# A change to a kernel

A Trainium2 kernel in raw Bass. Each change is traced through the code before it is run; then its result is given, and at the end why.

## The inputs

From the reference program:

~~~python
D_MODEL = 1024
BATCH = 1
SEQ = 256
DEPTH = 2
HEAD_DIM = 64
N_HEADS = D_MODEL // HEAD_DIM
D_FF = 4 * D_MODEL
DECAY_LORA = 64
AAA_LORA = 64
GATE_LORA = 160
N_SHIFT_MIX = 6
BLOCK_Q = 128
N_A_LAYERS = DEPTH // 2
N_B_LAYERS = DEPTH - N_A_LAYERS
NORM_EPS = 1e-6
GN_EPS = 64e-5
N_MIXERS = 2
NEG = -1e30
D_FF_2 = 4 * D_MODEL
RET_HEADS = 4
RET_DK = D_MODEL // RET_HEADS
RET_DV = 2 * RET_DK
RET_CHUNK = 128
RET_THETA = 10000.0
RET_IN = 2 * RET_HEADS * RET_DK + 2 * RET_HEADS * RET_DV
MOBA_HEADS = 8
MOBA_DH = D_MODEL // MOBA_HEADS
MOBA_BLOCK = 256
MOBA_TOPK = 3
MOBA_QCHUNK = 8
ROPE_THETA = 500000.0
ROPE_DIM = MOBA_DH // 4
MOBA_IN = 3 * MOBA_HEADS * MOBA_DH
_drawn_inputs = setup_inputs
def setup_inputs(seed=0):
    out = dict(first_inputs(seed))
    for name, value in second_inputs(seed + 1).items():
        if name != "x":
            out[name + "_2"] = value
    return out
def setup_inputs(seed=0):
    import zlib
    import numpy as np
    out = dict(_drawn_inputs(seed))
    spreads = {}
    factors = {'rwkv_w1': 8.0,
     'rwkv_w2': 8.0,
     'rwkv_a0': 2.977,
     'rwkv_a1': 3.052,
     'rwkv_a2': 3.171,
     'rwkv_k_k': 4.025,
     'rwkv_lnx_w': 2.787,
     'rwkv_lnx_b': 5.155,
     'kv_norm_g': 2.99,
     'k_norm_g': 5.84,
     'attn_norm_g': 5.918,
     'q_norm_g': 6.089,
     'ln_mlp_post_1_2': 2.787,
     'ln_mix_post_1_2': 2.904}
    for name, (base, spread) in spreads.items():
        noise = np.random.default_rng([zlib.crc32(name.encode()), seed]).standard_normal(out[name].shape)
        drawn = base * np.exp(spread * noise) if base else spread * noise
        out[name] = __import__('jax').numpy.asarray(drawn.astype(out[name].dtype))
    for name, factor in factors.items():
        out[name] = (out[name] * factor).astype(out[name].dtype)
    return out
~~~

## The kernel

This version passes the check below. Parts that the changes do not touch are left out, as marked.

~~~python
from contextlib import ExitStack
import numpy as np
import concourse.bass as bass
from concourse import mybir
F32 = mybir.dt.float32
F32R = mybir.dt.float32r
ACT = mybir.ActivationFunctionType
ALU = mybir.AluOpType
AXX = mybir.AxisListType.X
P = 128
D = 1024
T = 256
FF = 4096
MT = T // P
KT = D // P
RAW_RING, SPLIT_RING = 4, 2
UK, UN = 4, 512
# ... lines 18 to 123 left out
def build(nc, a, out):
    with ExitStack() as ctx:
        def sb(name, shape, dt=F32):
            return ctx.enter_context(nc.sbuf_tensor(name, shape, dt))
        def sem(name):
            return ctx.enter_context(nc.semaphore(name))
        X = sb("X", [P, MT, D])
        raw = sb("raw", [P, RAW_RING, UK, UN])
        whi = sb("whi", [P, SPLIT_RING, UK, UN], F32R)
        wlo = sb("wlo", [P, SPLIT_RING, UK, UN], F32R)
# ... lines 134 to 145 left out
        psum = [ctx.enter_context(nc.psum_tensor(f"bank{i}", [P, 512], F32)) for i in range(8)]
# ... lines 147 to 154 left out
        def gain(name, k):
            i = VECS.index(name)
# ... lines 157 to 159 left out
        norm_ss = small[:, 18:22].rearrange("p (m n) -> p m n", m=2)
        norm_ms, norm_rstd = small[:, 2:4], small[:, 4:6]
        norm_sd = small[:, 6:8]
        post_ss = small[:, 8:12].rearrange("p (m n) -> p m n", m=2)
        post_ms, post_sd, post_rstd = small[:, 12:14], small[:, 14:16], small[:, 16:18]
        eps_col = small[:, 22:23]
        norm_v, norm_w = small[:, 24:26], small[:, 26:28]
        bonus = small[:, 32:64]
        state_scale = small[:, 64:72]
# ... lines 169 to 174 stand in the diff
        XM = [at(6144, KT, T), at(4096, KT, T)]
        XA = at(14592, KT, T)
        w1s, a1s, g1s = at(8192, KT, LORA), at(8704, KT, LORA), at(9216, KT, GATE)
        w2s, a2s, g2a, g2b = at(10496, D), at(11520, D), at(12544, D), at(13568, D)
        QUARTER = GATE - P
        rT, kT, V, G = at(14592, KT, T), at(16640, KT, T), at(18688, MT, D), at(20736, MT, D)
        tw, ta, sga, sgb = at(22784, T), at(23040, T), at(23296, T), at(23552, T)
# ... lines 182 to 189 left out
        Y = at(0, MT, D)
# ... lines 191 to 193 left out
        M2 = [at(14592, 4, 3, P), raw[:, 2].rearrange("p k n -> p (k n)")[:, UN:4 * UN].rearrange(
            "p (h b t) -> p h b t", h=4, b=3)]
        KB = at(9264, 4, P)
        W = at(9264, D)
# ... lines 198 to 202 left out
        BONUS = raw[:, 2].rearrange("p k (a t) -> p (k a) t", a=2)
        YQS = [raw[:, 2, 0], raw[:, 2, 0]] + [at(10496, UN)] * 2
        LNROW = raw[:, 3].rearrange("p (i k) n -> p i (k n)", i=2)
        ones, mids = at(24064, P), small[:, 104:120].unsqueeze(2)
        SPREAD = at(23040, KT, P)
        fK, fKP, fV, fQ = at(0, KT, T), at(8240, NH, T), at(12336, MT, D), at(14384, KT, T)
# ... lines 209 to 213 left out
        fO, fCAUSAL = at(22192, MT, D), at(7200, 384)
        rDEC, rCOS, rSIN = at(0, RET_H, T), at(1024, T), at(1280, T)
        rQ, rK = at(1536, RET_H, 2, T), at(7168, RET_H, 2, T)
        rV, rG = at(9216, MT, 2 * D), at(13312, MT, 2 * D)
        rA, rB = [at(17408 + 512 * i, 2, T) for i in range(2)], [at(18432 + 512 * i, 2, T) for i in range(2)]
        rPT = [at(o, 384) for o in (19456, 19840, 17408, 17792)]
        RET_BANK = [4, 6, 4, 6]
        POST = at(20224, 2, D)
        PTMP = at(22272, 2, MT, UN)
        mQ, mCOS, mSIN, mSWAP, mCAUSAL = at(0, KT, T), at(2048, T), at(2304, T), at(2560, ROPE), at(2592, 384)
        mTMP, mTMP2 = at(2976, 2, T), at(3488, 2, T)
        mK, mV = at(7168, KT, T), at(9216, MT, D)
        mRB = at(4000, T)
# ... lines 227 to 232 stand in the diff
        x_in = [sem(f"x_in{i}") for i in range(4)]
        ident_in, const_in, vecs_in, lora_in = sem("ident_in"), sem("const_in"), sem("vecs_in"), sem("lora_in")
        lnrow_in, fox_in, ret_in, moba_in = sem("lnrow_in"), sem("fox_in"), sem("ret_in"), sem("moba_in")
        post_in, out_done = sem("post_in"), sem("out_done")
        ss_done, ms_done, sd_done, rstd_done, xn_ready = (sem(n) for n in (
            "ss_done", "ms_done", "sd_done", "rstd_done", "xn_ready"))
        xn_act = sem("xn_act")
        turned, turned_hi, turned_lo, hT_ready = sem("turned"), sem("turned_hi"), sem("turned_lo"), sem("hT_ready")
        residual, eps_ready = sem("residual"), sem("eps_ready")
        row_ready, half_done = sem("row_ready"), sem("half_done")
        pss_done, pms_done, psd_done, ptmp_done = (sem(n) for n in (
            "pss_done", "pms_done", "psd_done", "ptmp_done"))
        up_done, up_low, up_sum, square_done, h_hi, h_lo = (sem(n) for n in (
            "up_done", "up_low", "up_sum", "square_done", "h_hi", "h_lo"))
        dve_step, pool_step = sem("dve_step"), sem("pool_step")
        first_mixed, first_hi, first_lo, mixed, mix_hi, mix_lo, lora1, lora1_act, lora2, lora2_read = (sem(n) for n in (
            "first_mixed", "first_hi", "first_lo", "mixed", "mix_hi", "mix_lo", "lora1", "lora1_act", "lora2", "lora2_read"))
        lw_ready, centred, exps_ready, sq_ready, sums_ready, sums_ms, sums_sd, rn_ready, rn_spread, spread_read = (
            sem(n) for n in ("lw_ready", "centred", "exps_ready", "sq_ready", "sums_ready", "sums_ms", "sums_sd",
                             "rn_ready", "rn_spread", "spread_read"))
        bonus_prod, bonus_sum, bonus_read, prepared, rho_ready, scale_ready = (sem(n) for n in (
            "bonus_prod", "bonus_sum", "bonus_read", "prepared", "rho_ready", "scale_ready"))
        pair_prod, pair_masked, half_prod, half_ready, inv_prod, inv_doubled, step_prod, doubled = (sem(n) for n in (
            "pair_prod", "pair_masked", "half_prod", "half_ready", "inv_prod", "inv_doubled", "step_prod", "doubled"))
        first_masked, level_masked, bonus_copied, bonus_turned = (sem(n) for n in (
            "first_masked", "level_masked", "bonus_copied", "bonus_turned"))
        beta_prod, beta_ready, turn_prod, ti_ready, tt_ready, corner_prod, corner_ready, p1_prod, p1_ready, \
            t12_prod, t12_ready, t22_ready = (sem(n) for n in (
                "beta_prod", "beta_ready", "turn_prod", "ti_ready", "tt_ready", "corner_prod",
                "corner_ready", "p1_prod", "p1_ready", "t12_prod", "t12_ready", "t22_ready"))
        rhs_prod, rhs_ready, sa_prod, sa_ready, y_prod, y_ready, keys_turned, keys_ready, state_prod, \
            state_ready = (sem(n) for n in (
                "rhs_prod", "rhs_ready", "sa_prod", "sa_ready", "y_prod", "y_ready",
                "keys_turned", "keys_ready", "state_prod", "state_ready"))
        kappa_ready, cleared = sem("kappa_ready"), sem("cleared")
        y_centred, y_squared, gn_ms, gn_sd, y_done, gate_ready = (sem(n) for n in (
            "y_centred", "y_squared", "gn_ms", "gn_sd", "y_done", "gate_ready"))
        wf_hi, wf_lo, f_prod, f_z, f_abs, f_ln, negc_ready, zeroed, bias_in = (sem(n) for n in (
            "wf_hi", "wf_lo", "f_prod", "f_z", "f_abs", "f_ln", "negc_ready", "zeroed", "bias_in"))
        logits, masked, maxed, expd, e_turned, pt_ready, av_prod, att_out = (sem(n) for n in (
            "logits", "masked", "maxed", "expd", "e_turned", "pt_ready", "av_prod", "att_out"))
        rope_swapped, rope_cos, roped = sem("rope_swapped"), sem("rope_cos"), sem("roped")
        rotated, scores, decayed, ret_prod, ret_ss, ret_ms, ret_sd, ret_out = (sem(n) for n in (
            "rotated", "scores", "decayed", "ret_prod", "ret_ss", "ret_ms", "ret_sd", "ret_out"))
        block = ctx.enter_context(nc.Block())
        def raw_full(u):
            return 16 * (u // RAW_RING + 1)
        @block.sync
        def _(sp):
            def load_unit(name, u, row):
                if u >= RAW_RING:
                    sp.wait_ge(lo_done, u - RAW_RING + 1)
                sp.dma_start(raw[:, u % RAW_RING].rearrange("p k n -> p (k n)"), a["w_" + name][row])\
                    .then_inc(raw_landed[u % RAW_RING], 16)
            for q in range(4):
                m, f = q % 2, q // 2
                sp.dma_start(X[:, m, f * UN:(f + 1) * UN], a["x"][:, m, f * UN:(f + 1) * UN]).then_inc(x_in[q], 16)
# ... lines 290 to 298 left out
            for n, dst in (("w2", w2s), ("a2", a2s)):
                for b in range(4):
                    cols, rows = slice(2 * b * P, 2 * (b + 1) * P), slice(b % 2 * LORA, (b % 2 + 1) * LORA)
                    sp.dma_start(dst[rows, cols], a[n][:, cols]).then_inc(lora_in, 16)
            sp.dma_start(g2a[:, :], a["g2a"]).then_inc(lora_in, 16)
            for b in range(4):
                cols = slice(b % 2 * UN, (b % 2 + 1) * UN)
# ... lines 306 to 308 left out
            for name, kt, nn in GEMMS:
                if kt:
                    for i in range(nn * kt // UK):
# ... lines 312 to 321 left out
            for i in range(4):
                m, h = i // 2, i % 2
                sp.wait_ge(residual, 28 + i + 1)
                sp.dma_start(out[0, m * P:(m + 1) * P, h * UN:(h + 1) * UN], X[:, m, h * UN:(h + 1) * UN])\
                    .then_inc(out_done, 16)
            sp.wait_ge(out_done, 64)
        @block.scalar
        def _(act):
            done = [0]
            def hi_unit(u):
                act.wait_ge(raw_landed[u % RAW_RING], raw_full(u))
# ... lines 333 to 338 stand in the diff
                    done[0] += 1
            def square(name, q):
                n, m, f = NORM0[TI[name]], q % 2, q // 2
                if RESIDUALS[name]:
                    act.wait_ge(residual, RESIDUALS[name])
                else:
                    act.wait_ge(x_in[q], 16)
                if q >= 2:
                    act.wait_ge(ss_done, 4 * n + q - 1)
                act.activation(JUNK[:, m], X[:, m, f * UN:(f + 1) * UN], ACT.Square,
                               accum_out=norm_ss[:, m, f:f + 1]).then_inc(ss_done, 1)
            def root(name):
                act.wait_ge(ms_done, ROOTS[name] + 1)
                act.activation(norm_sd, norm_v, ACT.Sqrt).then_inc(sd_done, 1)
            def norm_first():
                for q in range(4):
                    square("rwkv", q)
                root("rwkv")
                act.wait_ge(rstd_done, 1)
                for f in range(2):
                    s = slice(f * UN, (f + 1) * UN)
                    act.activation(XN[:, 1, s], X[:, 1, s], ACT.Copy, scale=norm_rstd[:, 1:2]).then_inc(xn_act, 1)
            def fetch(func, i=0):
                act.activation(small[:, i:i + 1], eps_col, func)
            def turn_hi(name, banks=None):
                i = TI[name]
                _, g, kt, _, half = TURNS[i]
                for b in banks or range(kt // 2):
# ... lines 367 to 370 left out
                    if g is None:
                        x = turn_slot(name, b)
                        act.activation(XH[:, x:x + 2], src, ACT.Copy).then_inc(turned_hi, 1)
                        continue
                    for j in range(2):
                        k = 2 * b + j
                        ins = act.activation(XH[:, half * KT + k], src[:, j], ACT.Copy, scale=gain(g, k))
                    ins.then_inc(turned_hi, 1)
            def read_chunk(name, n, put, ahead=False):
                g, kt = CHUNK0[name] + n, dict((q[0], q[1]) for q in GEMMS)[name]
                ue = U0[name] + (n + 1) * kt // UK
                hi_upto(ue + 1)
                act.wait_ge(unit_used, ue)
                if ahead:
                    hi_upto(ue + 2)
                for j in range(2):
                    put(n, j, psum[(g % 2) * 2 + j]).then_inc(acc_read["act"], 1)
            def by_feature(dst):
                return lambda n, j, b: act.activation(
                    dst[:, 4 * n + 2 * j:4 * n + 2 * j + 2], b[:, :].rearrange("p (a t) -> p a t", a=2), ACT.Copy)
            def squared_and_scaled(dst, g):
                def put(n, j, b):
                    k = 4 * n + 2 * j
                    ins = act.activation(fSQ[:, k:k + 2], b[:, :].rearrange("p (a t) -> p a t", a=2), ACT.Square)
                    if n == 1 and j == 1:
                        ins.then_inc(sq_ready, 1)
                    for e in range(2):
                        ins = act.activation(dst[:, k + e], b[:, e * T:(e + 1) * T], ACT.Copy, scale=gain(g, k + e))
                    return ins
                return put
            def by_token_plain(dst):
                return lambda n, j, b: act.activation(dst[:, j, n * UN:(n + 1) * UN], b[:, :], ACT.Copy)
            def by_token(dst, func=ACT.Copy):
                return lambda n, j, b: act.activation(dst[:, j, n * UN:(n + 1) * UN], b[:, :], func,
                                                      scale=norm_rstd[:, j:j + 1])
            def mlp(i, after):
                b, name, t0 = U0[f"mlp{i}"], f"mlp{i}", 4 * MLP_STEPS * i
                def low_half(t):
                    if t % 4 < 3:
                        act.wait_ge(up_done, (t0 + t) // 4 * 3 + t % 4 + 1)
                    else:
                        act.wait_ge(unit_used, b + (t - 3 if t > 3 else 2))
                    if t0 + t >= 4:
                        act.wait_ge(up_sum, t0 + t - 3)
                    act.activation(UPL[:, t % 4], psum[up_bank(t)][:, T:2 * T], ACT.Copy).then_inc(up_low, 1)
                def hidden_hi(t):
                    act.wait_ge(square_done, t0 + t + 1)
                    act.activation(XH[:, KT + t % 8], HID[:, t % 4], ACT.Copy).then_inc(h_hi, 1)
# ... lines 419 to 431 left out
                    hidden_hi(4 * j + 2)
                    hidden_hi(4 * j + 3)
                    if j:
                        hi_upto(ua + 6)
                hi_upto(b + MLP_UNITS)
                if after:
                    hi_upto(b + MLP_UNITS + 1)
# ... lines 439 to 459 stand in the diff
                act.wait_ge(sums_ms, i + 1)
                r = rn if i == 0 else frn
                act.activation(r, r, ACT.Sqrt).then_inc(sums_sd, 1)
            def attention(a0, heads, L, E, PT, name):
                for h in range(heads + 1):
                    if h < heads:
                        act.wait_ge(maxed, a0 + h + 1)
                        if h >= 2:
                            act.wait_ge(e_turned, a0 + h - 1)
                        for m in range(MT):
                            c0, c1 = (0, P) if m == 0 else (P, 3 * P)
                            ins = act.activation(E[:, h % 2, c0:c1], L[:, h % 2, c0:c1], ACT.Exp,
                                                 bias=att_nmax[:, h % 4, m:m + 1],
                                                 accum_out=att_sum[:, h % 16, m:m + 1])
                        ins.then_inc(expd, 1)
                    if h >= 1:
                        g = h - 1
                        act.wait_ge(e_turned, a0 + g + 1)
                        if g >= 2:
                            act.wait_ge(av_prod, a0 + g - 1)
                        act.activation(PT[:, g % 2], psum[2 + g % 2][:, 0:384], ACT.Copy).then_inc(pt_ready, 1)
            act.wait_ge(vecs_in, 16)
            act.wait_ge(eps_ready, 1)
            norm_first()
            def first_turned(b):
                act.wait_ge(turned, b + 1)
                for j in range(2):
                    k = 2 * b + j
                    ins = act.activation(hT[:, k], bank_kt(4 + b)[:, j], ACT.Copy, scale=gain("rwkv_norm_g", k))
                ins.then_inc(hT_ready, 1)
            def first_to_hi(b):
                act.wait_ge(first_mixed, b + 1)
                act.activation(XH[:, 2 * b:2 * b + 2], XM[0][:, 2 * b:2 * b + 2], ACT.Copy).then_inc(first_hi, 1)
            first_turned(0)
            hi_upto(1)
            first_to_hi(0)
            for b in range(1, 4):
                first_turned(b)
            hi_upto(2)
            for b in range(1, 4):
                first_to_hi(b)
            def mix_to_hi(order, half):
                act.wait_ge(mixed, order)
                act.activation(XH[:, half * KT:(half + 1) * KT], XM[order % 2], ACT.Copy).then_inc(mix_hi, 1)
            hi_upto(3)
# ... lines 505 to 510 left out
            for q, (dst, func) in enumerate(((tw, ACT.Tanh), (ta, ACT.Copy))):
# ... lines 512 to 516 left out
            def low_rank_out(q, dst, bias):
                for b in range(4):
                    act.wait_ge(lora2, 4 * q + b + 1)
                    for j in range(2):
                        ins = act.activation(dst[:, 2 * b + j], bank_kt(4 + b)[:, j], ACT.Sigmoid,
                                             bias=gain(bias, 2 * b + j))
# ... lines 523 to 531 left out
            act.activation(lwT, sT, ACT.Copy, scale=-float(np.exp(-0.5))).then_inc(lw_ready, 1)
# ... lines 533 to 541 left out
            act.activation(E2, Lx, ACT.Exp, scale=-1.0).then_inc(exps_ready, 1)
# ... lines 543 to 563 left out
            def norm_square(r):
                act.wait_ge(y_centred, r + 1)
                act.activation(YQS[r], Y[:, r // 2, (r % 2) * UN:(r % 2 + 1) * UN], ACT.Square).then_inc(y_squared, 1)
            def norm_root(r):
                act.wait_ge(gn_ms, r + 1)
                act.activation(gn_var, gn_var, ACT.Sqrt).then_inc(gn_sd, 1)
# ... lines 570 to 572 left out
            for c in range(2):
# ... lines 574 to 592 left out
                for f in range(2):
                    act.wait_ge(doubled, 10 * c + 8 + f + 1)
                    act.activation(PM[c][HD:P, f], TT_[HD:P, f], ACT.Copy).then_inc(t22_ready, 1)
                for f in range(2):
                    act.wait_ge(t12_prod, 2 * c + f + 1)
                    act.activation(PM[c][0:HD, f], psum[6 + f][0:HD, :].rearrange("p (h s) -> p h s", h=KT),
                                   ACT.Copy, scale=-1.0).then_inc(t12_ready, 1)
                if c == 0:
                    act.wait_ge(bonus_sum, 1)
                    act.activation(rn, psum[7][:, 0:T], ACT.Copy).then_inc(bonus_copied, 1)
                for g in range(4):
                    G_ = 4 * c + g
                    act.wait_ge(rhs_prod, G_ + 1)
                    act.activation(SR[g % 2], psum[4][:, 0:256], ACT.Copy, scale=-1.0).then_inc(rhs_ready, 1)
                    if c == 0 and g == 0:
                        act.wait_ge(bonus_turned, 1)
                        for q in range(2):
                            act.activation(
                                bonus[:, q * NH:(q + 1) * NH].rearrange("p (b j f) -> p j b f", b=2, j=4),
                                psum[7][:, T + q * P:T + (q + 1) * P].rearrange("p (j w) -> p j w", j=4)[:, :, 0:4]
                                .rearrange("p j (b f) -> p j b f", b=2), ACT.Copy).then_inc(bonus_read, 1)
# ... lines 614 to 620 left out
                    act.activation(SA[g % 2], psum[4][:, 256:512], ACT.Copy).then_inc(sa_ready, 1)
                    act.wait_ge(y_prod, G_ + 1)
                    act.activation(Y[:, c, g * 256:(g + 1) * 256], psum[5][:, 0:256], ACT.Copy).then_inc(y_ready, 1)
# ... lines 624 to 649 left out
            act.activation(WFH, wf.rearrange("p k n -> p (k n)"), ACT.Copy).then_inc(wf_hi, 1)
# ... lines 651 to 658 left out
            act.activation(fl[0:NH, :], fl[0:NH, :], ACT.Exp, scale=-1.0).then_inc(f_abs, 1)
            act.wait_ge(f_abs, 2)
            act.activation(fl[0:NH, :], fl[0:NH, :], ACT.Ln, bias=1.0).then_inc(f_ln, 1)
# ... lines 662 to 685 left out
            def head_sums_of_squares(h):
                for m in range(MT):
# ... lines 688 to 690 left out
                    act.activation(JUNK[:, m], psum[RET_BANK[h] + m][:, :], ACT.Square,
                                   accum_out=ret_sums[:, 2 * h + m:2 * h + m + 1]).then_inc(ret_ss, 1)
            def head_root(h):
                act.wait_ge(ret_ms, h + 1)
                act.activation(ret_sums[:, 2 * h:2 * h + 2], ret_sums[:, 2 * h:2 * h + 2], ACT.Sqrt).then_inc(ret_sd, 1)
# ... lines 696 to 739 left out
            fetch(ACT.Exp)
# ... lines 741 to 745 left out
            fetch(ACT.Sqrt)
# ... lines 747 to 754 left out
        def _(dve):
            done = [0]
            steps = [0]
            def step(ins):
                steps[0] += 1
                ins.then_inc(dve_step, 1)
                dve.wait_ge(dve_step, steps[0])
            def lo_unit(u):
# ... lines 763 to 768 stand in the diff
                    done[0] += 1
            def stats(name):
                n = NORM0[TI[name]]
                dve.wait_ge(ss_done, 4 * (n + 1))
                step(dve.tensor_tensor(norm_ms, norm_ss[:, :, 0], norm_ss[:, :, 1], ALU.add))
                last = dve.tensor_scalar(norm_v, norm_ms, 1.0 / D, NORM_EPS, ALU.mult, ALU.add)
                if name in ROOTS:
                    last.then_inc(ms_done, 1)
                    dve.wait_ge(ms_done, ROOTS[name] + 1)
                else:
                    step(last)
                if name in ("mlp0", "mlp1"):
                    last = dve.reciprocal(norm_w, norm_v)
                elif name in ("mlp2", "mlp3"):
                    last = dve.scalar_tensor_tensor(norm_w, norm_v, NORM_EPS, norm_v, ALU.mult, ALU.mult)
                else:
                    if name == "kv":
                        dve.tensor_scalar(norm_w, norm_v, HD * NORM_EPS, None, ALU.mult)
                    dve.wait_ge(sd_done, ROOTS[name] + 1)
                    last = dve.reciprocal(norm_rstd, norm_sd)
                last.then_inc(rstd_done, 1)
                dve.wait_ge(rstd_done, n + 1)
            def norm_first():
                stats("rwkv")
                for f in range(2):
                    s = slice(f * UN, (f + 1) * UN)
                    dve.tensor_scalar(XN[:, 0, s], X[:, 0, s], norm_rstd[:, 0:1], None, ALU.mult).then_inc(xn_ready, 1)
            def turn_lo(name, banks=None):
                i = TI[name]
                _, g, kt, _, half = TURNS[i]
                for b in banks or range(kt // 2):
                    dve.wait_ge(turned_hi, SPLIT0[i] + b + 1)
                    src = bank_kt(turn_bank(name, b))
                    k = turn_slot(name, b)
                    if g is None:
                        dve.tensor_tensor(XL[:, k:k + 2], src, XH[:, k:k + 2].bitcast(F32), ALU.subtract)\
                            .then_inc(turned_lo, 1)
                        continue
                    for j in range(2):
                        ins = dve.scalar_tensor_tensor(XL[:, k + j], src[:, j], gain(g, 2 * b + j),
                                                       XH[:, k + j].bitcast(F32), ALU.mult, ALU.subtract)
                    ins.then_inc(turned_lo, 1)
            def residual_chunks(name, after):
                for n in range(2):
                    g = CHUNK0[name] + n
                    ue = U0[name] + 3 + n
                    lo_upto(ue + 1)
                    if n:
                        turn_lo(after, (0, 1))
                    dve.wait_ge(unit_used, ue)
                    for m in range(MT):
                        x = X[:, m, n * UN:(n + 1) * UN]
                        dve.tensor_tensor(x, x, psum[(g % 2) * 2 + m][:, :], ALU.add).then_inc(residual, 1)
            def mlp(i, after):
                b, name, t0 = U0[f"mlp{i}"], f"mlp{i}", 4 * MLP_STEPS * i
                def hidden(t):
                    dve.wait_ge(up_low, t0 + t + 1)
                    dve.tensor_tensor(UPZ[:, t % 2], psum[up_bank(t)][:, 0:T], UPL[:, t % 4], ALU.add)\
# ... lines 827 to 830 left out
                def hidden_lo(t):
                    dve.wait_ge(h_hi, t0 + t + 1)
                    dve.tensor_tensor(XL[:, KT + t % 8], HID[:, t % 4], XH[:, KT + t % 8].bitcast(F32), ALU.subtract)\
                        .then_inc(h_lo, 1)
                lo_upto(b + 2)
                for j in range(MLP_STEPS):
# ... lines 837 to 843 left out
                    for f in range(UK):
# ... lines 845 to 850 left out
                if after:
                    for n in range(2):
# ... lines 853 to 855 left out
                        dve.wait_ge(unit_used, b + MLP_UNITS - 1 + n)
                        for m in range(MT):
                            x = X[:, m, n * UN:(n + 1) * UN]
                            dve.scalar_tensor_tensor(x, psum[2 + 2 * n + m][:, :], norm_w[:, m:m + 1], x,
                                                     ALU.mult, ALU.add).then_inc(residual, 1)
                    lo_upto(b + MLP_UNITS + 2)
                    turn_lo(after, (2, 3))
# ... lines 863 to 888 stand in the diff
                dve.tensor_scalar(r, psum[bank][:, 0:T], scale, eps, ALU.mult, ALU.add).then_inc(sums_ms, 1)
            def head_inverses(i):
                r = rn if i == 0 else frn
                dve.wait_ge(sums_sd, i + 1)
                if i == 0:
                    step(dve.tensor_scalar(r, r, 1e-12, None, ALU.max))
                dve.reciprocal(r, r).then_inc(rn_ready, 1)
            def head_sums(i, scale, eps):
                head_means(i, scale, eps)
                head_inverses(i)
            def att_norm(a0, g, dh, O):
# ... lines 900 to 903 left out
                step(dve.reciprocal(s, s))
# ... lines 905 to 911 left out
            def attention(a0, heads, scale, L, CAUSAL, dh, O, name):
                per = 512 // (MT * dh)
                for h in range(heads + 4):
                    if h < heads:
# ... lines 916 to 918 left out
                        dve.scalar_tensor_tensor(L[:, h % 2], psum[h % 2][:, 0:384], scale, CAUSAL,
                                                 ALU.mult, ALU.add).then_inc(masked, 1)
                        dve.wait_ge(masked, a0 + h + 1)
                        for m in range(MT):
                            c0, c1 = (0, P) if m == 0 else (P, 3 * P)
                            ins = dve.tensor_reduce(att_nmax[:, h % 4, m:m + 1], L[:, h % 2, c0:c1], AXX, ALU.max,
# ... lines 925 to 933 left out
            dve.memset(eps_col, NORM_EPS).then_inc(eps_ready, 1)
            norm_first()
            def mix_tiles(order, mu, ks):
                dst = XA if order == 3 else XM[order % 2]
                for k in ks:
                    ins = dve.scalar_tensor_tensor(dst[:, k], xxT[:, k], gain(f"mu{mu}", k), hT[:, k],
                                                   ALU.mult, ALU.add)
                return ins
            def mix(order, mu):
                mix_tiles(order, mu, range(KT)).then_inc(mixed, 1)
            def mix_to_lo(j, order, half):
                dve.wait_ge(mix_hi, j)
                s = slice(half * KT, (half + 1) * KT)
                dve.tensor_tensor(XL[:, s], XM[order % 2], XH[:, s].bitcast(F32), ALU.subtract).then_inc(mix_lo, 1)
            def first_to_lo(b):
                dve.wait_ge(first_hi, b + 1)
                s = slice(2 * b, 2 * b + 2)
                dve.tensor_tensor(XL[:, s], XM[0][:, s], XH[:, s].bitcast(F32), ALU.subtract).then_inc(first_lo, 1)
            for b in range(4):
                s = slice(2 * b, 2 * b + 2)
                dve.wait_ge(hT_ready, b + 1)
                dve.tensor_tensor(xxT[:, s, 1:T], hT[:, s, 0:T - 1], hT[:, s, 1:T], ALU.subtract)
                step(dve.tensor_scalar(xxT[:, s, 0:1], hT[:, s, 0:1], -1.0, None, ALU.mult))
                mix_tiles(0, 2, range(2 * b, 2 * b + 2)).then_inc(first_mixed, 1)
                if b == 0:
                    lo_upto(1)
                    first_to_lo(0)
                if b == 2:
                    first_to_lo(1)
                    lo_upto(2)
                    first_to_lo(2)
            first_to_lo(3)
            mix(1, 1)
            lo_upto(3)
            dve.wait_ge(first_lo, 4)
            mix(2, 3)
# ... lines 970 to 990 left out
            step(dve.memset(ones, 1.0))
            lw16 = lwT.rearrange("p k (c t) -> p (k c) t", c=2)
            for q in range(2 * KT):
                ins = dve.tensor_tensor_scan(Lx[:, q, 1:LW], ones, lw16[:, q], 0.0, ALU.mult, ALU.add)
            step(ins)
            Lc = Lx.rearrange("p (k c) t -> p k c t", c=2)
            step(dve.tensor_copy(mids, Lx[:, :, HD:HD + 1]))
            mid2 = mids.rearrange("p (k c) o -> p k (c o)", c=2)
            step(dve.tensor_tensor(state_scale, Lc[:, :, 0, P], mid2[:, :, 0], ALU.subtract))
            step(dve.tensor_tensor(state_scale, state_scale, mid2[:, :, 1], ALU.add))
            dve.tensor_tensor(Lx, Lx, mids.broadcast_to((P, 2 * KT, LW)), ALU.subtract).then_inc(centred, 1)
# ... lines 1002 to 1020 left out
            dve.scalar_tensor_tensor(kT, sqT, 1.0, kT, ALU.add, ALU.mult).then_inc(prepared, 1)
# ... lines 1022 to 1030 left out
            def prepare(c):
# ... lines 1032 to 1034 left out
                for f in range(2):
                    dve.wait_ge(turn_prod, 2 * c + f + 1)
                    step(dve.tensor_tensor(TI_[:, f], bank8(6 + f), eight(0), ALU.mult))
                    dve.tensor_tensor(TI_[:, f], TI_[:, f], eight(1), ALU.add).then_inc(ti_ready, 1)
# ... lines 1039 to 1041 left out
            def level(c, i, work):
                for f in range(2):
# ... lines 1044 to 1046 left out
                    dve.tensor_tensor(TI_[rows, f], TI_[rows, f], bank8(6 + f)[rows], ALU.subtract).then_inc(inv_doubled, 1)
# ... lines 1048 to 1050 left out
                    else:
                        dve.wait_ge(step_prod, 2 * c + f + 1)
                        dve.tensor_tensor(TT_[:, f], TT_[:, f], bank8(f), ALU.subtract).then_inc(doubled, 1)
# ... lines 1054 to 1072 left out
            def group_norm(r, part):
# ... lines 1074 to 1082 left out
                elif part == 2:
                    dve.wait_ge(y_squared, r + 1)
                    step(dve.tensor_reduce(gn_var, YQS[r].rearrange("p (h d) -> p h d", h=8), AXX, ALU.add))
                    dve.tensor_scalar(gn_var, gn_var, 1.0 / HD, GN_EPS, ALU.mult, ALU.add).then_inc(gn_ms, 1)
# ... lines 1087 to 1097 left out
            def first_work(i):
# ... lines 1099 to 1102 left out
                if i == 4:
                    dve.wait_ge(rho_ready, 2)
                    dve.wait_ge(kappa_ready, 1)
                    dve.wait_ge(lo_done, U0["rwo"])
# ... lines 1107 to 1160 left out
            dve.tensor_tensor(WFL, wf.rearrange("p k n -> p (k n)"), WFH.bitcast(F32), ALU.subtract).then_inc(wf_lo, 1)
# ... lines 1162 to 1191 left out
            dve.tensor_scalar(fz[0:NH, :], fz[0:NH, :], fbias[0:NH, :], None, ALU.add).then_inc(f_z, 1)
# ... lines 1193 to 1220 left out
            for i, (name, dst) in enumerate((("rq", rQ), ("rk", rK))):
                for n in range(2):
                    g = CHUNK0[name] + n
                    ue = U0[name] + 2 * (n + 1)
                    lo_upto(ue + 1)
                    dve.wait_ge(unit_used, ue)
                    for j in range(2):
# ... lines 1228 to 1234 left out
                        dve.tensor_tensor(dst[:, h, 1], rB[s][:, 0], rA[s][:, 1], ALU.add).then_inc(rotated, 1)
# ... lines 1236 to 1245 left out
            def head_mean(h):
                dve.wait_ge(ret_ss, 2 * h + 2)
                q = ret_sums[:, 2 * h:2 * h + 2]
                dve.tensor_scalar(q, q, 1.0 / RET_DV, NORM_EPS, ALU.mult, ALU.add).then_inc(ret_ms, 1)
# ... lines 1250 to 1296 left out
            def read_scaled(name, dst, n):
                g, ue = CHUNK0[name] + n, U0[name] + 2 * (n + 1)
                lo_upto(ue + 1)
                dve.wait_ge(unit_used, ue)
# ... lines 1301 to 1304 left out
            def rope(i, name, src, b):
# ... lines 1306 to 1313 left out
                dve.tensor_tensor(x, mTMP[0:ROPE], mTMP2[0:ROPE], ALU.add).then_inc(roped, 1)
# ... lines 1315 to 1333 left out
        def _(pool):
# ... lines 1335 to 1350 left out
            def gate(r):
# ... lines 1352 to 1363 left out
                pool.tensor_tensor(w, w, LNROW[:, 1, cols], ALU.add).then_inc(pool_step, 1)
# ... lines 1365 to 1373 left out
            pool.wait_ge(lo_done, U0["rwo"])
# ... lines 1375 to 1411 left out
        def _(pe):
# ... lines 1413 to 1455 left out
            def chunk(name, n, form, half=0, kts=KT, ready=None, by_rows=False, mids=()):
# ... lines 1457 to 1460 left out
                for kg in range(kts // UK):
# ... lines 1462 to 1465 left out
                    pe.wait_ge(lo_done, u + 1)
# ... lines 1467 to 1489 left out
                    if by_rows and kg == kts // UK - 1:
                        for m in range(MT):
# ... lines 1492 to 1496 left out
                            if m == 0:
                                ins.then_inc(half_done, 1)
                    ins.then_inc(unit_used, 1)
# ... lines 1500 to 1505 left out
            def mlp(i, after):
                b, name, t0 = U0[f"mlp{i}"], f"mlp{i}", 4 * MLP_STEPS * i
                def up(u, j, kg):
                    pe.wait_ge(lo_done, u + 1)
# ... lines 1510 to 1529 left out
                    ins.then_inc(unit_used, 1)
                def down(u, n, j):
                    pe.wait_ge(lo_done, u + 1)
# ... lines 1533 to 1536 left out
                    for q in range(UK * MT):
# ... lines 1538 to 1543 left out
                        if by_rows and q == UK - 1:
                            ins.then_inc(half_done, 1)
                    ins.then_inc(unit_used, 1)
# ... lines 1547 to 1716 left out
            def r_tiles():
                g = CHUNK0["r"] + 1
                pe.wait_ge(acc_read["act"], READ_COUNT[g - 2][1])
                for kt in range(KT):
                    u, k = U0["r"] + 2 + kt // UK, kt % UK
                    pe.wait_ge(lo_done, u + 1)
# ... lines 1723 to 1727 left out
                    if k == UK - 1:
                        ins.then_inc(unit_used, 1)
# ... lines 1730 to 1883 left out
            def both_columns(name, ready, ahead, after=None):
                for kg in range(2):
                    for n in range(2):
# ... lines 1887 to 1889 left out
                        pe.wait_ge(lo_done, u + 1)
                        by_rows = after is None and kg == 1 and n == 1
                        for q in range(UK * MT):
# ... lines 1893 to 1903 left out
                            if by_rows and q == UK - 1:
                                ins.then_inc(half_done, 1)
                        ins.then_inc(unit_used, 1)
# ... lines 1907 to 2078 left out
~~~

## The check

Each version is built for the chip and then run in the instruction-level simulator with its race detector on. The run must end, and the outputs must be finite and agree with the reference within bounds. A version can fail by a data race, a semaphore race, a deadlock, NaN or inf, wrong values, a read of memory that it has not written, or a refusal by the build. The simulator fills memory that was never written with NaN and refuses most reads of bytes that still belong to an earlier tile. The race detector takes semaphore waits and drains, with what follows from them, as order. Queue order serves between TensorE's matmuls and transposes, except in the row-tile case below; on another engine it does not order a compute instruction's write after an earlier compute instruction's read, whatever the distance. It also counts as data races, when nothing orders them, two engines on one PSUM bank and 32-partition quadrant, reads included; two matmuls from different row tiles of one tiling mode into one bank and quadrant; and two Pool instructions in which different Q7 cores both read or both write the same 16 partitions, the cores being counted from each operand's start partition. A wait on an engine's compute instruction covers its earlier compute instructions. Most reads of SBUF or PSUM bytes last written under another tensor's name are refused, padding included.

## Change 1, to the kernel above

~~~diff
--- before.py
+++ after.py
@@ -169,6 +169,8 @@
         gn_mean, gn_var = small[:, 72:80], small[:, 88:96]
         XN, JUNK = at(4096, MT, D), at(6144, 2, UN)
         UPL, UPZ, HID = at(8240, 4, T), at(9264, 2, T), at(9776, 4, T)
+        def squares_order(i):
+            return ((0, 0), (0, 1), (1, 0), (1, 1)) if i in (0, 3) else ((0, 0), (1, 0), (0, 1), (1, 1))
         def up_bank(t):
             return (0, 1, 2, 3)[t] if t < 4 else (0, 1, 6, 7)[t % 4]
         hT, xxT = at(0, KT, T), at(2048, KT, T)
@@ -227,6 +229,7 @@
         mL, mE, mPT = at(11264, 2, 384), at(12032, 2, 384), at(12800, 2, 384)
         mO = at(13568, MT, D)
         raw_landed = [sem(f"raw_landed{i}") for i in range(RAW_RING)]
+        hi_half = sem("hi_half")
         hi_done, lo_done, unit_used = sem("hi_done"), sem("lo_done"), sem("unit_used")
         acc_read = {"act": sem("acc_read_act"), "dve": sem("acc_read_dve")}
         spread_in = sem("spread_in")
@@ -333,6 +336,15 @@
                 if u >= SPLIT_RING:
                     act.wait_ge(unit_used, u - SPLIT_RING + 1)
                 act.activation(whi[:, u % SPLIT_RING], raw[:, u % RAW_RING], ACT.Copy).then_inc(hi_done, 1)
+            def hi_halves(u):
+                act.wait_ge(raw_landed[u % RAW_RING], raw_full(u))
+                if u >= SPLIT_RING:
+                    act.wait_ge(unit_used, u - SPLIT_RING + 1)
+                for e in range(2):
+                    s = slice(e * UK // 2, (e + 1) * UK // 2)
+                    act.activation(whi[:, u % SPLIT_RING, s], raw[:, u % RAW_RING, s], ACT.Copy)\
+                        .then_inc(hi_done if e else hi_half, 1)
+                done[0] += 1
             def hi_upto(n):
                 while done[0] < min(n, UNITS):
                     hi_unit(done[0])
@@ -439,21 +451,26 @@
                     turn_hi(after, (0, 1))
                     hi_upto(b + MLP_UNITS + 2)
             def post_norm(i, u_of, bank0):
-                for n in range(2):
-                    hi_upto(u_of(n) + 1)
-                    for m in range(MT):
-                        if n == 0 or m:
-                            act.wait_ge(unit_used, u_of(n))
-                        else:
-                            act.wait_ge(half_done, i + 1)
-                        if n:
-                            act.wait_ge(pss_done, 4 * i + m + 1)
-                        act.activation(JUNK[:, m], psum[bank0 + 2 * n + m][:, :], ACT.Square,
-                                       accum_out=post_ss[:, m, n:n + 1]).then_inc(pss_done, 1)
-                        if n:
-                            act.wait_ge(pms_done, 2 * i + m + 1)
-                            act.activation(post_sd[:, m:m + 1], post_ms[:, m:m + 1], ACT.Sqrt, scale=1.0 / D,
-                                           bias=norm_w[:, m:m + 1] if i % 2 else eps_col).then_inc(psd_done, 1)
+                order = squares_order(i)
+                hi_upto(u_of(0) + 1)
+                for q, (n, m) in enumerate(order):
+                    if (q == 2 if i == 0 else q == 0) and i < 3:
+                        hi_upto(u_of(1))
+                        hi_halves(u_of(1))
+                    if m == 0 and n:
+                        act.wait_ge(half_done, i + 1)
+                    else:
+                        act.wait_ge(unit_used, u_of(n))
+                    if i in (1, 2) and (n, m) == (0, 0):
+                        act.wait_ge(ptmp_done, 4 * i + 1)
+                    if n:
+                        act.wait_ge(pss_done, 4 * i + order.index((0, m)) + 1)
+                    act.activation(JUNK[:, m], psum[bank0 + 2 * n + m][:, :], ACT.Square,
+                                   accum_out=post_ss[:, m, n:n + 1]).then_inc(pss_done, 1)
+                    if n:
+                        act.wait_ge(pms_done, 2 * i + m + 1)
+                        act.activation(post_sd[:, m:m + 1], post_ms[:, m:m + 1], ACT.Sqrt, scale=1.0 / D,
+                                       bias=norm_w[:, m:m + 1] if i % 2 else eps_col).then_inc(psd_done, 1)
             def head_squares(i, src):
                 act.activation(KKSQ if i == 0 else fSQ, src, ACT.Square).then_inc(sq_ready, 1)
             def head_roots(i):
@@ -763,6 +780,14 @@
                 dve.wait_ge(hi_done, u + 1)
                 dve.tensor_tensor(wlo[:, u % SPLIT_RING], raw[:, u % RAW_RING],
                                   whi[:, u % SPLIT_RING].bitcast(F32), ALU.subtract).then_inc(lo_done, 1)
+            def lo_halves(i, u):
+                for e in range(2):
+                    s = slice(e * UK // 2, (e + 1) * UK // 2)
+                    dve.wait_ge(hi_done if e else hi_half, u + 1 if e else i)
+                    ins = dve.tensor_tensor(wlo[:, u % SPLIT_RING, s], raw[:, u % RAW_RING, s],
+                                            whi[:, u % SPLIT_RING, s].bitcast(F32), ALU.subtract)
+                ins.then_inc(lo_done, 1)
+                done[0] += 1
             def lo_upto(n):
                 while done[0] < min(n, UNITS):
                     lo_unit(done[0])
@@ -863,26 +888,34 @@
             def post_norm(i, ue, bank0, row):
                 if i % 2 == 0:
                     dve.wait_ge(post_in, 16 * (i + 2))
+                order = squares_order(i)
                 def gained(n, m):
-                    dve.wait_ge(pss_done, 4 * i + 2 * n + m + 1)
+                    if i in (1, 2) and n == 0 and m == 0:
+                        dve.wait_ge(unit_used, ue - 1)
+                    else:
+                        dve.wait_ge(pss_done, 4 * i + order.index((n, m)) + 1)
                     dve.tensor_tensor(PTMP[:, n, m], psum[bank0 + 2 * n + m][:, :], POST[:, row, n * UN:(n + 1) * UN],
                                       ALU.mult).then_inc(ptmp_done, 1)
                 lo_upto(ue)
                 gained(0, 0)
-                gained(0, 1)
-                lo_upto(ue + 1)
+                if i in (0, 3):
+                    gained(0, 1)
+                if i < 3:
+                    lo_halves(i + 1, ue)
                 for m in range(MT):
-                    dve.wait_ge(pss_done, 4 * i + 3 + m)
+                    dve.wait_ge(pss_done, 4 * i + order.index((1, m)) + 1)
                     dve.tensor_tensor(post_ms[:, m:m + 1], post_ss[:, m, 0:1], post_ss[:, m, 1:2], ALU.add)\
                         .then_inc(pms_done, 1)
                     gained(1, m)
                     dve.wait_ge(psd_done, 2 * i + m + 1)
                     step(dve.reciprocal(post_rstd[:, m:m + 1], post_sd[:, m:m + 1]))
-                    dve.wait_ge(ptmp_done, 4 * i + 3 + m)
+                    dve.wait_ge(ptmp_done, 4 * i + (3 + m if i in (0, 3) else 2 + 2 * m))
                     for n in range(2):
                         x = X[:, m, n * UN:(n + 1) * UN]
                         dve.scalar_tensor_tensor(x, PTMP[:, n, m], post_rstd[:, m:m + 1], x, ALU.mult, ALU.add)\
                             .then_inc(residual, 1)
+                    if m == 0 and i in (1, 2):
+                        gained(0, 1)
             def head_means(i, scale, eps):
                 r, bank = (rn, 2) if i == 0 else (frn, 4)
                 dve.wait_ge(sums_ready, i + 1)
~~~

### Trace

1. Hunks in order.
- `squares_order(i)`: (n, m) order; i in 0, 3 keeps column order, i in 1, 2 gives (0,0),(1,0),(0,1),(1,1).
- New semaphore `hi_half`.
- ACT `hi_halves(u)`: fills `whi[:, u % 2]` in two halves, incrementing `hi_half`, then `hi_done`.
- ACT `post_norm`: new order, the next unit's split placed early, a `ptmp_done` wait for i in 1, 2, recomputed `pss_done` counts. It touches banks bank0 to bank0+3, `JUNK` and `post_ss`.
- DVE `lo_halves(i, u)`: fills `wlo` in two halves, with one `lo_done` increment.
- DVE `post_norm`: `gained(0,0)` waits on `unit_used` for i in 1, 2; `gained(0,1)` moves behind the m = 0 residuals; counts change on `pss_done` and `ptmp_done`.

2. Slices of the halves. `slice(e * UK // 2, (e + 1) * UK // 2)` with UK = 4 gives 0:2 and 2:4, so the whole slot is covered. ACT writes SBUF from SBUF and DVE reads two SBUF inputs from partition 0, the same operand kinds as `hi_unit` and `lo_unit`.

3. Does the half split keep the semaphore values? `hi_halves` gives one `hi_half` per call and one `hi_done`. Calls occur for i = 0, 1, 2, so `hi_half` reaches 1, 2, 3. DVE calls `lo_halves(i + 1, ue)` and waits for `hi_half` at 1, 2, 3, then `hi_done >= u + 1`. These match. `lo_done` rises once, on the second half, and a wait on it covers the first half.

4. Can a half overwrite live bytes? ACT waits for `raw_landed` and `unit_used >= u - 1` before either half. DVE's first half follows `hi_half`, so PE's reads of the old `wlo` slot are ordered before it. The SP reload of `raw` waits for `lo_done`, which follows both DVE reads and, through `hi_done`, both ACT reads. Ordered.

5. Is the unit number right? The calls of `post_norm` are left out. The old ACT code took `hi_upto(u_of(1) + 1)` and DVE took `lo_upto(ue + 1)`, so ue = u_of(1) fits. `residual_chunks` uses U0+3+n and the MLP residuals b+MLP_UNITS-1+n, which gives u_of(0) = ue - 1 for four-unit projections in `both_columns` and for MLPs. `hi_upto(u_of(1))` leaves the ACT counter at ue, and `lo_upto(ue)` leaves DVE's there, provided neither was already ahead. The shown ACT MLP stops at `hi_upto(b + MLP_UNITS)` without `after`, which agrees. Some other callers are not printed.

6. ACT and DVE at i = 0. Squares (0,0),(0,1) give `pss_done` 1, 2. DVE does `gained(0,0)` and `gained(0,1)`. At q = 2 ACT runs `hi_upto(u_of(1))` and the halves, then (1,0) on `half_done` 1 and `pss_done >= 1`. DVE then waits for 3 and 4. `ptmp_done` becomes 1, 2, 3, 4, and the waits are 3 and 4. This is the old sequence apart from the halves.

7. Is there a cycle at i = 1, where ACT waits on `ptmp_done` and DVE on ACT? ACT first finishes `hi_upto(ue)` and both halves; the halves need `unit_used >= ue - 1`. DVE's `lo_upto(ue)` needs `hi_done` ue, which is available. The last PE unit needs `lo_done` ue, which DVE gives before any post-norm wait. `gained(0,0)` waits for `unit_used >= ue - 1` and makes `ptmp_done` 5. ACT's (0,0) waits for 5 and gives `pss_done` 5; (1,0) waits for `half_done` 2 and `pss_done >= 5`, gives 6. It then waits for `pms_done` 3, which DVE gives after `pss_done >= 6`. ACT gives `psd_done` 3, and DVE takes the reciprocal. No wait points backwards.

8. Rest of i = 1. `gained(1,0)` makes `ptmp_done` 6 and the wait is 4+2 = 6. After two residuals, `gained(0,1)` waits for `pss_done` 7, which ACT's third square gives after (1,0)'s Sqrt, and makes `ptmp_done` 7. For m = 1 DVE waits for `pss_done` 8, `gained(1,1)` makes 8, and the wait is 4+4 = 8. At i = 2 the values are 9 to 12, with waits 10 and 12. At i = 3 they are 13 to 16, with waits 15 and 16; no next unit exists, so omitting the split agrees with the `UNITS` clamp.

9. Do ACT and DVE meet in a PSUM bank? The Trainium skill's "PSUM — Partial Sum Buffer" page counts reads against reads as collisions. Bank0: DVE reads first and ACT waits for `ptmp_done` 4i+1. Bank0+2: `gained(1,0)` follows `pss_done` 4i+2. Bank0+1 follows 4i+3, and bank0+3 follows 4i+4. PE may still be writing bank0+2 or bank0+3 when bank0 is read; those are different banks.

10. `JUNK` and `post_ss`. ACT's (1,m) rewrites `JUNK[:, m]`; its wait is `order.index((0, m)) + 1`, that is 4i+1 for m = 0 and 4i+3 for m = 1, exactly the earlier writer. The sum of `post_ss[:, m]` waits for (1,m)'s square, and (0,m) precedes it on ACT in both orders.

11. `PTMP` reuse across i. `gained(0,0)` at i = 1 overwrites what i = 0's residual instruction read, and the DVE queue alone does not order that. The residuals feed the next turn, whose results PE consumes before `unit_used` reaches ue-1, so the new wait carries the order. `POST` rows are reloaded on waits left out; the final counts per i of `residual` and `ptmp_done` are unchanged, although `gained(0,1)` now comes after two residuals.

12. Could PE turn the m = 0 rows into bank0+1 before the late `gained(0,1)` reads it? PE's turn waits and `turn_bank` are left out. The old code also left bank0+3 unread after the m = 0 residuals, so an early turn needed other banks there. Printed code turns during an MLP whose sums occupy banks 2 to 5, which points to separate turn banks. The next `up` into banks 0 to 3 needs all tokens turned, hence all residuals. No fault follows from the printed lines.

13. The riskiest new access is the early DVE read of bank0 at i = 1, 2. It is closed by `dve.wait_ge(unit_used, ue - 1)` against PE and `act.wait_ge(ptmp_done, 4 * i + 1)` against ACT. The remaining doubt is hidden PE and SP waits that might rely on the old place of `gained(0,1)`. The forecast is a pass.

Verdict before the run: it passes the check (chance of passing: 84 in 100).

### Result

The version passed the check.

## Why change 1 passed

A near version failed with a data race:

~~~text
PsumBankConflict: PSUM bank conflict (core 0): Activation READ(bank2) and the earlier DVE READ(bank2) both use PSUM bank 2, partitions 0-31, and nothing orders them: the earlier instruction is DVE instruction #852 and engine Activation is only synchronized with DVE instructions through #847.
Prior Instruction I-4146 : DVE TensorTensor wait:S[half_done]>=1 out=[dt.float32@arena_set+23296:[[24320, 128], [1, 512]]] in=[dt.float32@bank2_set:[[512, 128], [1, 512]], dt.float32@arena_set+20736:[[24320, 128], [1, 512]]] op=AluOpType.mult  update:S[ptmp_done]++1
[cut]
~~~

From that version to this one (the hunks that bear on the fault; 5 others are left out):

~~~diff
--- before.py
+++ after.py
@@ -465,4 +462,6 @@
                     else:
                         act.wait_ge(unit_used, u_of(n))
+                    if i in (1, 2) and (n, m) == (0, 0):
+                        act.wait_ge(ptmp_done, 4 * i + 1)
                     if n:
                         act.wait_ge(pss_done, 4 * i + order.index((0, m)) + 1)
@@ -896,10 +891,8 @@
                 order = squares_order(i)
                 def gained(n, m):
-                    if n == 0:
-                        dve.wait_ge(unit_used, ue - (4 if i == 0 else 1))
-                    elif m == 0:
-                        dve.wait_ge(half_done, i + 1)
+                    if i in (1, 2) and n == 0 and m == 0:
+                        dve.wait_ge(unit_used, ue - 1)
                     else:
-                        dve.wait_ge(unit_used, ue)
+                        dve.wait_ge(pss_done, 4 * i + order.index((n, m)) + 1)
                     dve.tensor_tensor(PTMP[:, n, m], psum[bank0 + 2 * n + m][:, :], POST[:, row, n * UN:(n + 1) * UN],
                                       ALU.mult).then_inc(ptmp_done, 1)
@@ -909,10 +902,10 @@
                     gained(0, 1)
                 if i < 3:
-                    lo_halves(i + 2, ue)
+                    lo_halves(i + 1, ue)
                 for m in range(MT):
-                    gained(1, m)
                     dve.wait_ge(pss_done, 4 * i + order.index((1, m)) + 1)
                     dve.tensor_tensor(post_ms[:, m:m + 1], post_ss[:, m, 0:1], post_ss[:, m, 1:2], ALU.add)\
                         .then_inc(pms_done, 1)
+                    gained(1, m)
                     dve.wait_ge(psd_done, 2 * i + m + 1)
                     step(dve.reciprocal(post_rstd[:, m:m + 1], post_sd[:, m:m + 1]))
~~~

The change could most easily have broken in `gained`, where DVE multiplies out of the PSUM bank that ACT squares. The near version's message names such a pair at i = 0: `bank2_set` is bank0+2, output offset 23296 is PTMP's 22272 plus 2·512, and `S[half_done]>=1` is that version's `dve.wait_ge(half_done, i + 1)`. ACT's square of (1,0) waits for the same `half_done`, so PE released both readers and nothing ordered them.

In the passing version this multiply waits for `dve.wait_ge(pss_done, 4 * i + order.index((n, m)) + 1)`, value 3 at i = 0, which the square of (1,0) itself increments. `gained(1, m)` also stands after a wait on the same count. The one multiply that goes first, (0,0) at i = 1 and 2, is covered from the other side by ACT's `act.wait_ge(ptmp_done, 4 * i + 1)`: 5 and 9.

The deciding rule, that two engines on one bank and quadrant need an order even for two reads, is in the message. The Trainium skill's "PSUM — Partial Sum Buffer" page agrees and gives it as a measured hardware error on trn2. The near version on a chip: not run.

The trace in hindsight. The forecast was right. Step 9 decided it, with the counts of steps 6 to 8, but it gives the i = 1, 2 pattern for every i. "ACT waits for `ptmp_done` 4i+1" is false at i = 0, 3, where DVE's (0,0) waits for `pss_done` 4i+1. "`gained(1,0)` follows `pss_done` 4i+2" is there 4i+3, and "Bank0+1 follows 4i+3" is 4i+2. Step 10's "4i+3 for m = 1" is likewise 4i+2 at i = 0, 3.

Steps 5, 11 and 12 rest on left-out callers and PE lines. For step 11 the printed `step` waits in DVE's `stats` can order the PTMP reuse without the guess about PE. The pass settles for the simulator the doubts about unit numbers and turn banks.

To carry over. When a PSUM read on ACT or DVE is moved earlier, check for each bank and each value of the order index that one reader is ordered after the other, for example by a wait on the other's increment. A shared wait on PE's completion does not order the two reads.
